# Two-stage transformer stack with mixed token mixers and mixture of experts

A Trainium2 kernel in Tile, and a series of changes to it. Each change is traced through the code, then its result is given.

The kernel runs 256 tokens, held as two row blocks in `h`, through layers of projections, token mixers, feed-forward blocks and an expert layer. `chunk` loads each weight chunk into a `raw` tile on the sync queue. ScalarE and VectorE then split it into a high part `wh` and a low part `wl`, and `mm3` sums three TensorE products of split operands in PSUM. `stream` applies each chunk to both row blocks and keeps up to `LAG` chunks pending for the second, while generator tasks interleave transposes, gating and routing. Data dependencies and the slots of the tags `raw`, `wh`, `wl`, `pc`, `ps` and `pw` order the work.

## The inputs

The reference program's inputs, by name, type and shape:

~~~text
x: float32 [1, 256, 1024]
p: float32 [2, 1, 256, 256]
ffn1_norm: float32 [2, 1024]
ffn1_w_gate: float32 [2, 1024, 2752]
ffn1_w_up: float32 [2, 1024, 2752]
ffn1_w_down: float32 [2, 2752, 1024]
mix_norm: float32 [2, 1024]
w_in: float32 [2, 1024, 7688]
m_conv_w: float32 [2, 4, 2048]
m_conv_b: float32 [2, 2048]
m_igate_b: float32 [2, 4]
m_fgate_b: float32 [2, 4]
m_out_norm: float32 [2, 1024]
a_q_norm: float32 [2, 64]
a_k_norm: float32 [2, 64]
a_sinks: float32 [2, 16]
w_branch_m: float32 [2, 1024, 1024]
w_branch_a: float32 [2, 1024, 1024]
w_out: float32 [2, 1024, 1024]
ffn2_norm: float32 [2, 1024]
ffn2_w_gate: float32 [2, 1024, 2752]
ffn2_w_up: float32 [2, 1024, 2752]
ffn2_w_down: float32 [2, 2752, 1024]
ple_norm: float32 [2, 1024]
ple_gate_w: float32 [2, 1024, 1024]
ple_proj_w: float32 [2, 256, 1024]
w_in_2: float32 [2, 1024, 3336]
conv_w_2: float32 [2, 4, 1536]
a_ln_g_2: float32 [2, 256]
a_ln_b_2: float32 [2, 256]
a_ws_2: float32 [2, 4, 128, 128]
a_bs_2: float32 [2, 4, 128]
b_a_log_2: float32 [2, 4]
b_dt_bias_2: float32 [2, 4]
b_norm_g_2: float32 [2, 128]
w_out_2: float32 [2, 1024, 1024]
ln1_g_2: float32 [2, 1024]
ln1_b_2: float32 [2, 1024]
ln2_g_2: float32 [2, 1024]
ln2_b_2: float32 [2, 1024]
ffn_w_gate_2: float32 [1, 1024, 2816]
ffn_w_up_2: float32 [1, 1024, 2816]
ffn_w_down_2: float32 [1, 2816, 1024]
moe_router_2: float32 [1, 1024, 8]
moe_w_gate_2: float32 [1, 8, 1024, 2816]
moe_w_up_2: float32 [1, 8, 1024, 2816]
moe_w_down_2: float32 [1, 8, 2816, 1024]
~~~

## The kernel

This version passes the check below. Parts that the changes do not touch are left out, as marked.

~~~python
from contextlib import ExitStack
import ml_dtypes
import numpy as np
import concourse.bass as bass
import concourse.tile as tile
from concourse import mybir
F32 = mybir.dt.float32
F32R = mybir.dt.float32r
BF16 = mybir.dt.bfloat16
I32 = mybir.dt.int32
AF = mybir.ActivationFunctionType
ALU = mybir.AluOpType
AX = mybir.AxisListType
D = 1024
T = 256
KD = D // 128
DEPTH = 2
FF1 = 2752
FF2 = 2816
EPS = 1e-6
NPIECE = 39
NROW = 6
NRAW = 4
NSPLIT = 6
LAG = 2
MIX1 = "vtvtotot"
def n_tiles(n):
    out, c = [], 0
    while n - c >= 1024 or n - c in (512, 768):
        out.append((c, 512))
        c += 512
    r = n - c
    if r > 512:
        a = (r // 2 + 127) // 128 * 128
        out += [(c, a), (c + a, r - a)]
    elif r:
        out.append((c, r))
    return out
def k_tiles(k):
    return [(c, min(128, k - c)) for c in range(0, k, 128)]
def group(s):
    return 4 if s > 256 else 8
def lay_cols(w, tiles=None):
    k, n = w.shape
    parts = []
    for c, s in tiles or n_tiles(n):
        gr = group(s)
        for g in range(0, k // 128, gr):
            m = min(gr, k // 128 - g)
            b = w[g * 128:(g + m) * 128, c:c + s].reshape(m, 128, s)
            parts.append(b.transpose(1, 0, 2).reshape(-1))
    return np.concatenate(parts)
def lay_rows(w):
    k, n = w.shape
    parts = []
    kt = k_tiles(k)
    for i in range(0, len(kt), 2):
        pair = kt[i:i + 2]
        if len(pair) == 2 and pair[1][1] == 128:
            b = w[pair[0][0]:pair[0][0] + 256].reshape(2, 128, n).transpose(1, 0, 2)
            parts.append(b.reshape(-1))
        else:
            for c, s in pair:
                parts.append(w[c:c + s].reshape(-1))
    return np.concatenate(parts)
class FT:
    def __init__(self, K, name, wide=False):
        self.K, self.name, self.wide, self.p = K, name, wide, {}
    def piece(self, i, b, t):
        key = (i, b // 2) if self.wide else (i, b // 4, t)
        if key not in self.p:
            for j in range(2):
                self.p[(j,) + key[1:]] = self.K.piece([128, 2, T] if self.wide else [128, 4, 128], F32R, self.name)
        return self.p[key]
    def blocks(self, i, b, m, t, w=128):
        p = self.piece(i, b, t)
        if self.wide:
            return p[:w, b % 2:b % 2 + m, t * 128:(t + 1) * 128]
        return p[:w, b % 4:b % 4 + m]
    def per(self):
        return 2 if self.wide else 4
    def stat(self, b, t, w=128):
        return tuple(self.blocks(i, b, 1, t, w).rearrange("p k t -> p (k t)") for i in range(2))
    def mov(self, b):
        return tuple(self.piece(i, b, 0)[:, b % 2] for i in range(2))
class Kernel:
    def __init__(self, tc, A, ctx):
        self.tc, self.nc, self.A = tc, tc.nc, A
        nc = self.nc
        pool = lambda name, bufs=1, **k: ctx.enter_context(tc.tile_pool(name=name, bufs=bufs, **k))
        self.cst = pool("cst")
        self.wp = pool("wp")
        self.sm = pool("sm")
        self.act = pool("act")
        self.pm = pool("pm", space=bass.MemoryType.PSUM)
        self.h = self.cst.tile([128, 2, D], F32, name="h")
        self.clock, self.tasks, self.count, self.depth = 0.0, [], 0, 0
    def spawn(self, gen, delay=0.0):
        self.count += 1
        t = [self.clock + delay, self.count, gen, False]
        self.tasks.append(t)
        return t
    def advance(self, t):
        self.depth += 1
        try:
            t[0] = self.clock + next(t[2])
        except StopIteration:
            t[3] = True
            self.tasks.remove(t)
        self.depth -= 1
    def step(self):
        while True:
            ready = [t for t in self.tasks if t[0] <= self.clock]
            if not ready:
                return
            self.advance(min(ready, key=lambda t: t[1]))
    def join(self, *ts):
        while not all(t[3] for t in ts):
            self.step()
            rest = [t for t in ts if not t[3]]
            if rest:
                self.clock = max(self.clock, min(t[0] for t in self.tasks))
    def mm(self, out, lhsT, rhs, start=True, stop=True):
        n = 1
        for d in out.shape[1:]:
            n *= d
        self.clock += max(n, 256) / 2400.0 if lhsT.dtype == F32R else max(n, 128) / 600.0
        return self.nc.tensor.matmul(out, lhsT, rhs, start=start, stop=stop)
    def tr(self, out, src):
        self.clock += 0.11
        return self.nc.tensor.transpose(out, src, self.ident)
    def load_consts(self):
        nc = self.nc
        self.ident = self.const("c_ident", 128)
        self.mhalf = self.cst.tile([128, 32], F32, name="mhalf")
        nc.vector.memset(self.mhalf, -0.5)
        warm = self.small([128, 1], "warm")
        nc.scalar.activation(warm, self.mhalf[:, 0:1], AF.Tanh)
    def load_consts_1(self):
        nc = self.nc
        self.identb = self.cst.tile([128, 128], BF16, name="identb")
        nc.vector.tensor_copy(self.identb, self.ident)
        self.le = self.const("c_le", 128)
        self.gt = self.const("c_gt", 128)
        self.band = self.const("c_band", 256, BF16)
        self.neg = self.band[:, 128:]
        self.ones = self.cst.tile([128, 128], F32, name="ones")
        nc.vector.memset(self.ones, 1.0)
        self.kz = [self.cst.tile([128, 2, T], F32, name=f"kz{j}") for j in range(4)]
        for p in self.kz:
            for c in range(2):
                nc.gpsimd.memset(p[64 - 64 * c:128 - 64 * c, c], 0.0)
    def load_consts_2(self):
        self.cos = self.const("c_cos", 128).rearrange("p (t d) -> p t d", t=2)
        self.sin = self.const("c_sin", 128).rearrange("p (t d) -> p t d", t=2)
        self.dmask = self.const("c_dmask", 256, BF16)
        self.dnum = self.const("c_dnum", 256, BF16)
        self.lev = self.const("c_lev", 128, BF16)
        self.levT = self.const("c_levT", 7 * 128, BF16).rearrange("p (l s) -> p l s", s=128)
        self.iota = self.const("c_iota", 256)
        self.before = self.const("c_before", 64, BF16).rearrange("p (e j) -> p e j", j=8)
    def const(self, name, n, dt=F32):
        t = self.cst.tile([128, n], dt, name=name)
        self.nc.scalar.dma_start(t, self.A[name])
        return t
    def piece(self, shape, dt=F32, name="pc"):
        return self.act.tile(shape, dt, tag="pc", name=name, bufs=NPIECE)
    def row(self, shape):
        return self.act.tile(shape, F32, tag="row", name="row", bufs=NROW)
    def t1(self, shape, name="t1", dt=F32):
        return self.act.tile(shape, dt, tag="t1", name=name, bufs=6)
    def small(self, shape, tag, bufs=1, dt=F32):
        return self.sm.tile(shape, dt, tag=tag, name=tag, bufs=bufs)
    def ps(self):
        tag = "pw" if self.depth else "ps"
        return self.pm.tile([128, 512], F32, tag=tag, name=tag, bufs=4)
    def bcast_row(self, src, n, tag=None, eng=None):
        out = []
        for c in range(0, n, 512):
            m = min(512, n - c)
            t = self.row([128, m]) if tag is None else self.small([128, m], tag)
            (eng or self.nc.scalar).dma_start(t, bass.AP(tensor=src.tensor, offset=src.offset + c, ap=[[0, 128], [1, m]]))
            out.append(t)
        return out if tag is None else out[0]
    def chunk(self, src, off, p, m, s):
        nc = self.nc
        f = m * s
        raw = self.wp.tile([128, 2048], F32, tag="raw", name="raw", bufs=NRAW)
        nc.sync.dma_start(raw[:p, :f], bass.AP(tensor=src.tensor, offset=src.offset + off, ap=[[f, p], [1, f]]))
        out = []
        step = max(1, 1024 // s)
        for j in range(0, m, step):
            n = min(step, m - j)
            wh = self.wp.tile([128, 1024], F32R, tag="wh", name="wh", bufs=NSPLIT)
            wl = self.wp.tile([128, 1024], F32R, tag="wl", name="wl", bufs=NSPLIT)
            r = raw[:p, j * s:(j + n) * s]
            nc.scalar.activation(wh[:p, :n * s], r, AF.Copy)
            nc.vector.tensor_tensor(wl[:p, :n * s], r, wh[:p, :n * s].bitcast(F32), op=ALU.subtract)
            out += [(wh[:p, i * s:(i + 1) * s], wl[:p, i * s:(i + 1) * s]) for i in range(n)]
        return out
    def chunks_cols(self, src, off, k, tiles):
        for i, (c, s) in enumerate(tiles):
            gr = group(s)
            for g in range(0, k // 128, gr):
                m = min(gr, k // 128 - g)
                w = self.chunk(src, off, 128, m, s)
                off += 128 * m * s
                yield i, [(g + j,) + w[j] for j in range(m)]
    def chunks_rows(self, src, off, k, n):
        kt = k_tiles(k)
        for i in range(0, len(kt), 2):
            pair = kt[i:i + 2]
            if len(pair) == 2 and pair[1][1] == 128:
                w = self.chunk(src, off, 128, 2, n)
                off += 256 * n
                yield [(i + j, 128) + w[j] for j in range(2)]
            else:
                for j, (c, s) in enumerate(pair):
                    w = self.chunk(src, off, s, 1, n)
                    off += s * n
                    yield [(i + j, s) + w[0]]
    def mm3(self, ps, a, b, start, stop):
        self.mm(ps, a[0], b[0], start, False)
        self.mm(ps, a[0], b[1], False, False)
        self.mm(ps, a[1], b[0], False, stop)
    def rstd(self, out, var):
        n = 1
        for s in out.shape[1:]:
            n *= s
        e = self.mhalf[:, :n]
        if len(out.shape) == 3:
            e = e.rearrange("p (a b) -> p a b", b=out.shape[2])
        self.nc.gpsimd.tensor_tensor(out, var, e, op=ALU.pow)
    def split(self, dst, b0, m, t, ps, last=128):
        nc = self.nc
        b = b0
        while b < b0 + m:
            n = min(dst.per() - b % dst.per(), b0 + m - b)
            w = 128
            if last != 128 and b + n == b0 + m:
                if n > 1:
                    n -= 1
                else:
                    w = last
            hi, lo = dst.blocks(0, b, n, t, w), dst.blocks(1, b, n, t, w)
            p3 = ps[:w, (b - b0) * 128:(b - b0 + n) * 128].rearrange("p (k t) -> p k t", t=128)
            nc.scalar.activation(hi, p3, AF.Copy)
            nc.vector.tensor_tensor(lo, p3, hi.bitcast(F32), op=ALU.subtract)
            b += n
    def to_T(self, src, n, dst, b0, t, last=128):
        ps = self.ps()
        for j in range(n):
            w = last if j == n - 1 else 128
            self.tr(ps[:w, j * 128:(j + 1) * 128], src[:, j * 128:j * 128 + w])
        self.split(dst, b0, n, t, ps, last)
    def norm_prep(self, gain, wide=False, eng=None):
# ... lines 257 to 259 left out
        def chain(t):
# ... lines 261 to 266 left out
            for c in range(2):
                xn.append(self.piece([128, 512], F32, "xn"))
                nc.vector.scalar_tensor_tensor(xn[c], self.h[:, t, c * 512:(c + 1) * 512], ss[:, 1:2], gb[c], op0=ALU.mult, op1=ALU.mult)
            yield 1.5
# ... lines 271 to 275 left out
    def raw_prep(self, wide=False):
        x = FT(self, "x", wide)
        def chain(t):
            yield 1.0
            for c in range(2):
                self.to_T(self.h[:, t, c * 512:(c + 1) * 512], 4, x, 4 * c, t)
                yield 0.0
            yield 1.0
        return self.prep(x, chain)
    def prep(self, x, chain):
        x.chain, x.task = chain, {}
        return x
    def go(self, x, t, delay=0.0):
        if x is not None:
            x.task[t] = self.spawn(x.chain(t), delay)
    def need(self, x, *ts):
        for t in ts:
            if t in getattr(x, "task", {}):
                self.join(x.task[t])
    def stream(self, chunks, n, use):
        pend = []
        for i, ch in enumerate(chunks):
            use(0, ch)
            self.step()
            pend.append(ch)
            while len(pend) > (LAG if i < LAG or i >= n - LAG else 1):
                use(1, pend.pop(0))
                self.step()
        for ch in pend:
            use(1, ch)
            self.step()
    def proj(self, x, src, off, k, tiles, evac):
        nk = k // 128
        ps = {}
        def use(t, c):
            i, ch = c
            s = tiles[i][1]
            self.need(x, t)
            if ch[0][0] == 0:
                ps[i, t] = self.ps()
            for kk, wh, wl in ch:
                self.mm3(ps[i, t][:, :s], x.stat(kk, t), (wh, wl), kk == 0, kk == nk - 1)
            if ch[-1][0] == nk - 1:
                evac(i, t, ps.pop((i, t))[:, :s])
        self.stream(self.chunks_cols(src, off, k, tiles), sum((nk + group(s) - 1) // group(s) for c, s in tiles), use)
    def proj_T(self, x, src, off, k, tiles, evac):
        self.need(x, 0, 1)
        for i, ch in self.chunks_cols(src, off, k, tiles):
            ps = self.ps()
            s = tiles[i][1]
            for c in range(0, s, 128):
                w = min(128, s - c)
                for kk, wh, wl in ch:
                    self.mm3(ps[:w, 2 * c:2 * c + T], (wh[:, c:c + w], wl[:, c:c + w]), x.mov(kk), kk == 0, kk == k // 128 - 1)
            evac(i, ps)
            self.step()
    def rows_proj(self, x, src, k, evac):
        nb = (k + 127) // 128
        ps = {}
        def use(t, ch):
            self.need(x, t)
            for kk, p, wh, wl in ch:
                if kk == 0:
                    ps[t] = [self.ps() for n in range(2)]
                if ("blk", kk, t) in getattr(x, "task", {}):
                    self.join(x.task["blk", kk, t])
                for n in range(2):
                    self.mm3(ps[t][n], x.stat(kk, t, p), (wh[:, n * 512:(n + 1) * 512], wl[:, n * 512:(n + 1) * 512]),
                             kk == 0, kk == nb - 1)
            if ch[-1][0] == nb - 1:
                evac(t, ps.pop(t))
        self.stream(self.chunks_rows(src, 0, k, D), (nb + 1) // 2 + (1 if k % 128 else 0), use)
    def ffn(self, x, gate, down, ff, evac_down):
        nc = self.nc
# ... lines 350 to 353 left out
        def chain(g, n, b, t, last):
            yield 1.2
            self.to_T(g, n, hT, b, t, last=last)
            yield 1.0
# ... lines 358 to 374 left out
    def add_h(self, scale, nxt):
        def ev(t, ps):
            for n in range(2):
                hs = self.h[:, t, n * 512:(n + 1) * 512]
                self.nc.vector.scalar_tensor_tensor(hs, ps[n], scale, hs, op0=ALU.mult, op1=ALU.add)
            self.go(nxt, t, 1.0)
        return ev
    def conv_silu2(self, out, ps, w, b):
        nc = self.nc
        y = self.t1([128, T], "cy")
        if b is None:
            nc.scalar.activation(y, ps, AF.Copy, scale=w[:, 3:4])
        else:
            nc.scalar.activation(y, ps, AF.Identity, scale=w[:, 3:4], bias=b)
# ... lines 389 to 409 left out
    def row_scale(self, ss, shape, scale, eps, tag):
        r = self.small(shape, tag, 2)
        self.nc.vector.tensor_scalar(r, ss, scale, eps, op0=ALU.mult, op1=ALU.add)
        o = self.small(shape, tag + "o", 2)
        self.rstd(o, r)
        return o
    def swa(self, za, l, haT):
# ... lines 417 to 422 left out
        def prep(t):
# ... lines 424 to 446 left out
            for j in range(4):
                for c in range(2):
                    p = slice(64 * c, 64 * c + 64)
                    nc.scalar.activation(kz[j][p, c, t * 128:(t + 1) * 128], ps[p, j * 128:(j + 1) * 128], AF.Copy, scale=gq[p, 1:2])
            for b in range(0, 8, 4):
                ps = self.ps()
# ... lines 453 to 456 left out
                for j in (0, 2):
# ... lines 458 to 460 left out
                    nc.scalar.activation(aqT[g][:, :, t * 128:(t + 1) * 128],
                                         ps[:, j * 128:(j + 2) * 128].rearrange("p (j t) -> p j t", t=128), AF.Copy, scale=gq[:, 0:1])
            yield 4.0
        pT = {}
        def unit(t, kv, u, last):
# ... lines 466 to 480 left out
            v.tensor_scalar(nm, mx, -1.0, None, op0=ALU.mult)
            v.tensor_tensor(es, sinks[:, h0:h0 + nh], mx, op=ALU.subtract)
            for j in range(nh):
                nc.scalar.activation(s[:, j], p3[:, j], AF.Exp, bias=nm[:, j:j + 1], scale=0.125, accum_out=den[:, j:j + 1])
# ... lines 485 to 503 left out
        def lane(i):
            for n, un in enumerate(units):
                if n % 2 == i:
                    yield from unit(*un)
# ... lines 508 to 512 left out
        def whole():
            ts = [self.spawn(prep(t)) for t in range(2)]
            while not all(t[3] for t in ts):
                yield 0.5
            ts = [self.spawn(lane(i), 1.5 * i) for i in range(2)]
            while not all(t[3] for t in ts):
                yield 0.5
        return whole()
    def trans_p(self, s, nh, t, pt, u):
        ps = self.ps()
        for b in range(t + 1):
            for j in range(nh):
                self.tr(ps[:, (b * nh + j) * 128:(b * nh + j + 1) * 128], s[:, j, b * 128:(b + 1) * 128])
        for b in range(t + 1):
            self.nc.scalar.activation(pt[b][:, u:u + nh], ps[:, b * nh * 128:(b + 1) * nh * 128].rearrange("p (j t) -> p j t", t=128), AF.Copy)
    def mlstm_decay(self, za, l, P, m):
# ... lines 529 to 539 left out
        G = [self.piece([128, 4, 128], F32, "G") for t in range(2)]
# ... lines 541 to 632 left out
        def ev(i, t, ps):
            za[t][i] = self.piece([128, tiles[i][1]], F32, "za")
            nc.scalar.activation(za[t][i], ps, AF.Copy)
# ... lines 636 to 647 left out
        def ev_qk(c, ps):
            qk[c // 2] = self.piece([128, 2, T], F32, "qk")
            for j in range(2):
                self.conv_silu2(qk[c // 2][:, j], ps[:, j * T:(j + 1) * T], cw[:, c + j], cw[:, c + j, 4:5])
        def ev_v(i, t, ps):
            vt[t][i] = self.piece([128, 512], F32, "vt")
            nc.scalar.activation(vt[t][i], ps, AF.Copy)
        def ev_o(i, t, ps):
            o = tho[t][i] = self.piece([128, 512], F32, "tho")
            nc.scalar.activation(o, ps, AF.Tanh, scale=0.5)
            nc.vector.scalar_tensor_tensor(o, o, 1.0, gn[i], op0=ALU.add, op1=ALU.mult)
# ... lines 659 to 671 left out
        def ev(i, t, ps):
            gates[t][i] = self.piece([128, 512], F32, "gate")
            nc.scalar.activation(gates[t][i], ps, AF.Tanh, scale=0.5)
        self.proj(x, w, off, D, t512 * 2, ev)
        self.join(swa)
        def ev(i, t, ps):
            o = gates[t][i]
            nc.vector.scalar_tensor_tensor(o, o, 1.0, ps, op0=ALU.add, op1=ALU.mult)
# ... lines 680 to 682 left out
        def chain(o, i, t):
            yield 1.5
            self.to_T(o, 4, mT, 4 * i, t)
            yield 1.0
        def ev(i, t, ps):
            o, u = gates[t][i], gates[t][2 + i]
            nc.vector.scalar_tensor_tensor(u, u, 1.0, ps, op0=ALU.add, op1=ALU.mult)
            nc.vector.tensor_tensor(o, o, u, op=ALU.add)
            task = self.spawn(chain(o, i, t))
            for j in range(4):
                mT.task["blk", 4 * i + j, t] = task
# ... lines 694 to 705 left out
        def ev(i, t, ps):
            pp[t][i] = self.piece([128, 512], F32, "pp")
            nc.scalar.activation(pp[t][i], ps, AF.Copy)
        self.proj(pT, A["ple_proj_w"][l], 0, 256, [(0, 512), (512, 512)], ev)
        def ev(t, ps):
            for n in range(2):
                h = self.h[:, t, n * 512:(n + 1) * 512]
                th = self.piece([128, 512], F32, "th")
                nc.scalar.activation(th, ps[n], AF.Tanh, scale=0.5)
                nc.vector.scalar_tensor_tensor(th, th, 1.0, pp[t][n], op0=ALU.add, op1=ALU.mult)
                nc.vector.scalar_tensor_tensor(h, th, 0.5, h, op0=ALU.mult, op1=ALU.add)
            self.go(nxt, t, 2.5)
# ... lines 718 to 746 left out
    def dilated(self, zc, yT, y0):
# ... lines 748 to 765 left out
        for t in range(2):
# ... lines 767 to 770 left out
            p3 = ps.rearrange("p (j t) -> p j t", t=128)
            nc.scalar.activation(qT[:, :, t * 128:(t + 1) * 128], p3[:, :2], AF.Copy)
            for j in range(2):
                for c in range(2):
                    p = slice(64 * c, 64 * c + 64)
                    nc.scalar.activation(kz[j][p, c, t * 128:(t + 1) * 128], p3[p, 2 + j], AF.Copy)
            yield 1.5
        def unit(t, u, pt):
# ... lines 779 to 800 left out
        def out(t, pt):
            o = self.ps()
            for j in range(2):
                for c in range(2):
                    h = 2 * j + c
                    for b in range(t + 1):
                        self.mm(o[64 * c:64 * c + 64, j * 128:(j + 1) * 128],
                                zc[b][1][:, 132 + 64 * h:132 + 64 * (h + 1)], pt[b][:, h], b == 0, b == t)
            self.split(yT, y0, 2, t, o)
        def one(t):
            pt = [self.piece([128, 4, 128], F32, "cpT") for _ in range(t + 1)]
            ts = [self.spawn(unit(t, u, pt), 1.0 * u) for u in range(0, 4, 4 // (t + 1))]
            while not all(x[3] for x in ts):
                yield 0.3
            out(t, pt)
            yield 1.0
        yield from one(0)
        yield from one(1)
    def delta_gates(self, zc, l, be, E):
# ... lines 820 to 832 left out
        G = [self.piece([128, 4, 128], F32, "dG") for _ in range(2)]
# ... lines 834 to 852 left out
    def delta(self, kqv, be, E, gates, ys):
# ... lines 854 to 861 left out
        def scales(i, o):
            sqs = []
            for g in range(2):
                sqs.append(self.piece([128, 2, T], F32, "dsq"))
                nc.scalar.activation(sqs[-1], kqv[2 * i + g], AF.Square)
            yield 2.0
# ... lines 868 to 883 left out
        def m_part(t, b):
            e = E[t] if b == t else E[2]
            ps = self.ps()
            for h in range(4):
                mm(hs(ps, h), k(h, t), k(h, b))
            M = Ms[t, b] = pc("dM")
            for h in range(4):
                v.scalar_tensor_tensor(M[:, h], hs(ps, h), row[:, t, h:h + 1], e[:, h], op0=ALU.mult, op1=ALU.mult)
        def inverse(t):
            b4 = lambda a: a[:, None, :].to_broadcast([128, 4, 128])
            M = Ms[t, t]
# ... lines 895 to 898 left out
            v.tensor_tensor(r, blk(ps), b4(self.levT[:, 0]), op=ALU.mult)
            v.tensor_tensor(r, b4(self.ident), r, op=ALU.subtract)
            yield 1.6
            for l in range(1, 7):
# ... lines 903 to 910 left out
                for h in range(4):
                    mm(hs(ps, h), tT[:, h], y[:, h])
                v.tensor_tensor(r, r, blk(ps), op=ALU.subtract)
                yield 0.9
        def a_part():
# ... lines 916 to 943 left out
        for t, b in order:
            m_part(t, b)
            yield 0.0
            if b == t:
                ts.append(self.spawn(inverse(t), 2.0))
        ts.append(self.spawn(a_part(), 1.0))
        while not all(t[3] for t in ts):
            yield 0.3
        w = []
        for t in range(2):
            vb = As["v", t]
            if t:
                ps = self.ps()
                for h in range(4):
                    mm(hs(ps, h), As["m"][:, h], w[0][:, h])
                v.tensor_tensor(vb, vb, blk(ps), op=ALU.subtract)
                yield 1.0
            ps = self.ps()
            for h in range(4):
                mm(hs(ps, h), R[t][:, h], vb[:, h])
            wt = pc("dw")
            nc.scalar.activation(wt, blk(ps), AF.Copy)
            w.append(wt)
            yield 0.8
            def out(t):
# ... lines 969 to 985 left out
    def trans4(self, a, o):
        ps = self.ps()
        for h in range(4):
            self.tr(ps[:, h * 128:(h + 1) * 128], a[:, h])
        self.nc.scalar.activation(o, ps.rearrange("p (h s) -> p h s", s=128), AF.Copy)
        return o
    def add_ln(self, g, b, nxt, out=None):
        nc, v = self.nc, self.nc.vector
        alpha = (2.0 * DEPTH) ** 0.25
        gb, bb = self.bcast_row(g, D), self.bcast_row(b, D)
        def ev(t, ps, sums=None):
            h = self.h[:, t]
            st = self.small([128, 6], "lst", 2)
            if sums is None:
                sums = st[:, 0:2]
                for n in range(2):
                    c = slice(n * 512, (n + 1) * 512)
                    v.scalar_tensor_tensor(h[:, c], h[:, c], alpha, ps[n], op0=ALU.mult, op1=ALU.add, accum_out=sums[:, n:n + 1])
            v.tensor_tensor(st[:, 2:3], sums[:, 0:1], sums[:, 1:2], op=ALU.add)
            v.tensor_scalar(st[:, 2:3], st[:, 2:3], -1.0 / D, None, op0=ALU.mult)
            junk = self.piece([128, D], BF16, "junk")
            nc.scalar.activation(junk, h, AF.Square, bias=st[:, 2:3], accum_out=st[:, 3:4])
            v.tensor_scalar(st[:, 4:5], st[:, 3:4], 1.0 / D, 1e-5, op0=ALU.mult, op1=ALU.add)
            self.rstd(st[:, 5:6], st[:, 4:5])
            for n in range(2):
                c = slice(n * 512, (n + 1) * 512)
                v.scalar_tensor_tensor(h[:, c], h[:, c], st[:, 2:3], gb[n], op0=ALU.add, op1=ALU.mult)
            for n in range(2):
                c = slice(n * 512, (n + 1) * 512)
                v.scalar_tensor_tensor(h[:, c], h[:, c], st[:, 5:6], bb[n], op0=ALU.mult, op1=ALU.add)
                if out is not None:
                    nc.sync.dma_start(out[:, t, c], h[:, c])
            self.go(nxt, t, 1.0)
        return ev
    def mix2(self, l, x, nxt):
# ... lines 1021 to 1026 left out
        def ev(i, t, ps):
            zc[t][i] = self.piece([128, 388], F32, "zc")
            nc.scalar.activation(zc[t][i], ps, AF.Copy)
        self.proj(x, w, off, D, [(0, 388), (388, 388)], ev)
        off += D * 776
# ... lines 1032 to 1035 left out
        def ev_T(c, ps):
            kqv[c // 2] = self.piece([128, 2, T], F32, "kqv")
            for j in range(2):
                self.conv_silu2(kqv[c // 2][:, j], ps[:, j * T:(j + 1) * T], cw[:, c + j], None)
            if c % 4 == 2:
                kqv["kqv"[c // 4]] = True
        def part(i):
            self.proj_T(x, w, off, D, [(0, 256), (256, 256)], lambda c, ps: ev_T(4 * i + 2 * c, ps))
        ys = [None, None]
        part(0)
        off += D * 512
        delta = self.spawn(self.delta(kqv, be, E, gates, ys), 2.0)
        K = {"ln_g": self.bcast_row(A["a_ln_g_2"][l], 256, "alg"), "ln_b": self.bcast_row(A["a_ln_b_2"][l], 256, "alb")}
        K["ws"] = self.row([128, 4, 128])
        nc.scalar.dma_start(K["ws"], A["a_ws_2"][l])
        nc.gpsimd.tensor_tensor(K["ws"], K["ws"], self.le[:, None, :].to_broadcast([128, 4, 128]), op=ALU.mult)
        K["bs"] = self.small([128, 4], "abs")
        nc.scalar.dma_start(K["bs"], A["a_bs_2"][l])
        gm = []
        def ev(i, t, ps):
            gm.append(self.spawn(self.gmlp(ps, t, K, yT, 2)))
        self.proj(x, w, off, D, [(0, 512)], ev)
        off += D * 512
        part(1)
        off += D * 512
        ng = self.bcast_row(A["b_norm_g_2"][l], 128, "dng")
        v.tensor_scalar(ng, ng, 0.5, None, op0=ALU.mult)
        zs = [None, None]
        def ev(i, t, ps):
            z = zs[t] = self.piece([128, 512], F32, "zs")
            z3 = z.rearrange("p (h d) -> p h d", d=128)
            nc.scalar.activation(z, ps, AF.Tanh, scale=0.5)
            v.scalar_tensor_tensor(z, z, 1.0, ps, op0=ALU.add, op1=ALU.mult)
            v.tensor_tensor(z3, z3, ng[:, None, :].to_broadcast([128, 4, 128]), op=ALU.mult)
        self.proj(x, w, off, D, [(0, 512)], ev)
        off += D * 512
        part(2)
        yT.task = {}
        def fin(t):
            while ys[t] is None:
                yield 0.3
            z3 = zs[t].rearrange("p (h d) -> p h d", d=128)
            yield 3.0
            v.tensor_tensor(z3, z3, ys[t], op=ALU.mult)
            yield 0.8
            self.to_T(zs[t], 4, yT, 4, t)
            yield 1.0
        fs = [self.spawn(fin(t)) for t in range(2)]
        for t in range(2):
            for b in range(8):
                yT.task["blk", b, t] = [dil, dil, gm[t], gm[t]][b] if b < 4 else fs[t]
        self.rows_proj(yT, A["w_out_2"][l], D, self.add_ln(A["ln1_g_2"][l], A["ln1_b_2"][l], nxt))
    def moe(self, x):
        nc, A, v = self.nc, self.A, self.nc.vector
        rw = self.t1([128, KD, 8], "rw")
        nc.scalar.dma_start(rw, A["moe_router_2"])
        rh = [self.t1([128, KD, 8], n, F32R) for n in ("rh", "rl")]
        v.tensor_copy(rh[0], rw)
        v.tensor_tensor(rh[1], rw, rh[0].bitcast(F32), op=ALU.subtract)
        rt = self.small([128, 3, 2, 8], "rt")
        sel, pos, cmb = [rt[:, i] for i in range(3)]
        over = self.small([128, 1], "rover", dt=I32)
        xt = [[[None] * 2 for t in range(2)] for i in range(2)]
        def tokens(t):
            while not x.task[t][3]:
                yield 0.5
            for c in range(2):
                for i in range(2):
                    xt[i][t][c] = self.piece([128, 512], F32R, "xt")
                h = self.h[:, t, c * 512:(c + 1) * 512]
                nc.scalar.activation(xt[0][t][c], h, AF.Copy)
                v.tensor_tensor(xt[1][t][c], h, xt[0][t][c].bitcast(F32), op=ALU.subtract)
                nc.scalar.activation(h, h, AF.Copy, scale=(2.0 * DEPTH) ** 0.25)
        def router():
            while not (x.task[0][3] and x.task[1][3]):
                yield 0.5
            ps = self.ps()
            for k in range(KD):
                self.mm3(ps[:8, :T], (rh[0][:, k], rh[1][:, k]), x.mov(k), k == 0, k == KD - 1)
            lT = self.t1([8, T], "lT")
            nc.scalar.activation(lT, ps[:8, :T], AF.Copy)
            yield 0.5
            ps = self.ps()
            for t in range(2):
                nc.tensor.transpose(ps[:, 8 * t:8 * t + 8], lT[:, t * 128:(t + 1) * 128], self.ident[:8, :8])
            yield 0.5
            self.route(ps[:, :16].rearrange("p (t e) -> p t e", e=8), sel, cmb)
            yield 2.5
            ps = self.ps()
            mm = self.mm
            mm(ps[:, 0:8], self.le, sel[:, 0])
            mm(ps[:, 8:16], self.ones, sel[:, 0], True, False)
            mm(ps[:, 8:16], self.le, sel[:, 1], False, True)
            mm(ps[:, 16:24], self.ones, sel[:, 0], True, False)
            mm(ps[:, 16:24], self.ones, sel[:, 1], False, True)
            v.tensor_tensor(pos, ps[:, 0:16].rearrange("p (t e) -> p t e", e=8), sel, op=ALU.mult)
            v.tensor_scalar(pos, pos, -1.0, None, op0=ALU.add)
            top = self.small([128, 2], "rtop")
            v.tensor_reduce(top[:, 0:1], ps[:, 16:24], AX.X, ALU.max)
            v.tensor_scalar(top[:, 0:1], top[:, 0:1], -128.0, 0.0, op0=ALU.add, op1=ALU.max)
# ... lines 1136 to 1141 left out
        def ev(i, t, ps):
            if i == 0:
                g[t] = self.piece([128, 512], F32, "ga")
                nc.scalar.activation(g[t], ps, AF.Silu)
            else:
                v.tensor_tensor(g[t], g[t], ps, op=ALU.mult)
        self.proj(x, A["moe_gu_2"], 0, D, n_tiles(FF2)[:1] * 2, ev)
        self.join(routed)
        sums = self.small([128, 2, 2], "sums")
# ... lines 1151 to 1177 left out
    def gather(self, xt, pos, cmb, e0, first, out, g=None):
# ... lines 1179 to 1181 left out
        for t in range(2):
            for j in range(2):
                v.tensor_scalar(s[:, t, j], self.iota[:, first:first + 128], pos[:, t, e0 + j:e0 + j + 1], None, op0=ALU.is_equal)
        nc.scalar.activation(sr, s, AF.Copy)
        yield 1.5
        if g:
# ... lines 1188 to 1192 left out
            p3 = ps.rearrange("p (b s) -> p b s", s=128)
            nc.scalar.activation(hh[0], p3, AF.Copy)
            v.tensor_tensor(hh[1], p3, hh[0].bitcast(F32), op=ALU.subtract)
            out.append(hh)
        xe = FT(self, "xe", wide=True)
        for k in range(0, KD, 2):
            for i in range(2):
                ps = self.ps()
                for kk in range(2):
                    f = (k + kk) * 128
                    for t in range(2):
                        self.mm(ps[:, kk * T:(kk + 1) * T], xt[i][t][f // 512][:, f % 512:f % 512 + 128],
                                sr[:, t].rearrange("p j s -> p (j s)"), t == 0, t == 1)
                nc.scalar.activation(xe.piece(i, k, 0), ps.rearrange("p (k s) -> p k s", k=2), AF.Copy)
            yield 0.0 if g else 3.0
        ps = self.ps()
# ... lines 1209 to 1211 left out
        sT = self.piece([128, 2, 2, 128], F32R, "ST")
        nc.scalar.activation(sT, ps.rearrange("p (j t s) -> p j t s", j=2, t=2), AF.Copy)
        ps = self.ps()
        cm = self.small([128, 2], "cm", 2)
# ... lines 1216 to 1221 left out
    def experts(self, xt, pos, cmb, first, sums, g=None):
# ... lines 1223 to 1228 left out
        def back(e, down, sT, cm):
            j = e % 2
            yh = []
            for c in range(2):
                yh.append([self.piece([128, 512], F32R, "yh") for _ in range(2)])
                nc.scalar.activation(yh[c][0], down[c], AF.Copy, scale=cm[:, j:j + 1])
                v.scalar_tensor_tensor(yh[c][1], down[c], cm[:, j:j + 1], yh[c][0].bitcast(F32), op0=ALU.mult, op1=ALU.subtract)
            yield 2.0
            for t in range(2):
# ... lines 1238 to 1247 left out
        def turn(g, nb, hh):
            yield 1.2
            ps = self.ps()
            for b in range(nb):
                self.tr(ps[:, b * 128:(b + 1) * 128], g[:, b * 128:(b + 1) * 128])
            hh += [self.piece([128, 4, 128], F32R, "hh") for _ in range(2)]
            p3 = ps[:, :nb * 128].rearrange("p (b s) -> p b s", s=128)
            nc.scalar.activation(hh[0][:, :nb], p3, AF.Copy)
            v.tensor_tensor(hh[1][:, :nb], p3, hh[0][:, :nb].bitcast(F32), op=ALU.subtract)
            yield 1.0
        def up(x, n, j, gen):
            s = tiles[n][1]
            g = self.piece([128, 512], F32, "ga")
            for m in range(2):
                ps = self.ps()
                for _ in range(KD // group(s)):
                    i, ch = next(gen)
                    for kk, wh, wl in ch:
                        self.mm3(ps[:, :s], x.stat(kk, j), (wh, wl), kk == 0, kk == KD - 1)
                    self.step()
                if m == 0:
# ... lines 1269 to 1273 left out
        def dn(n, hT, task, down, gen):
            for _ in range(tiles[n][1] // 256):
                for kk, p, wh, wl in next(gen):
                    self.join(task)
                    if kk == 0:
                        down.extend(self.ps() for _ in range(2))
                    b = kk - tiles[n][0] // 128
                    for c in range(2):
                        self.mm3(down[c], (hT[0][:, b], hT[1][:, b]), (wh[:, c * 512:(c + 1) * 512], wl[:, c * 512:(c + 1) * 512]),
                                 kk == 0, kk == FF2 // 128 - 1)
                self.step()
        prev, last = None, None
        for e in range(8):
# ... lines 1287 to 1291 left out
            n0 = 1 if g and e == 0 else 0
            gen_gu = self.chunks_cols(A["moe_gu_2"], e * size_gu + n0 * 2 * D * tiles[0][1], D, [x for x in tiles[n0:] for _ in range(2)])
            gen_dn = self.chunks_rows(A["moe_dn_2"], e * size_dn, FF2, D)
            for n in range(nt):
# ... lines 1296 to 1307 left out
    def run(self, x, out):
        nc, A = self.nc, self.A
        rows = lambda a: a.rearrange("(t p) d -> p t d", p=128)
        nc.sync.dma_start(self.h[:, 0], rows(x)[:, 0])
        self.load_consts()
        y = self.norm_prep(A["ffn1_norm"][0], eng=nc.sync)
        self.go(y, 0)
        self.need(y, 0)
        def second(x):
            nc.sync.dma_start(self.h[:, 1], rows(x)[:, 1])
            self.load_consts_1()
            yield from y.chain(1)
        y.task[1] = self.spawn(second(x), 1.0)
        x = y
        for l in range(DEPTH):
            nxt = self.norm_prep(A["mix_norm"][l], wide=True)
            self.ffn(x, A["ffn1_gu"][l], A["ffn1_dn"][l], FF1, self.add_h(0.5, nxt))
# ... lines 1325 to 1329 left out
            self.ffn(x, A["ffn2_gu"][l], A["ffn2_dn"][l], FF1, self.add_h(0.5, nxt))
            x, nxt = nxt, self.norm_prep(A["ffn1_norm"][l + 1]) if l + 1 < DEPTH else self.raw_prep(wide=True)
            self.ple(l, x, nxt)
            x = nxt
        for l in range(DEPTH):
            nxt = self.raw_prep(wide=l % 2 == 1)
            self.mix2(l, x, nxt)
# ... lines 1337 to 1347 left out
NEG = -1.0e30
def consts():
# ... lines 1350 to 1355 left out
    for l in range(7):
        b = 1 << l
        lev.append((i[:, None] // (2 * b) == i[None, :] // (2 * b)) & (i[:, None] // b % 2 == 1) & (i[None, :] // b % 2 == 0))
    lev = [m.astype(np.float32) for m in lev]
    off = 128 + i[:, None] - np.arange(256)[None, :]
# ... lines 1361 to 1366 left out
    return {
# ... lines 1368 to 1373 left out
        "c_iota": np.tile(np.arange(256, dtype=np.float32), (128, 1)),
        "c_before": half(np.tile((np.arange(8)[None, :] < np.arange(8)[:, None]).astype(np.float32).reshape(-1), (128, 1))),
# ... lines 1376 to 1418 left out
def lay_pairs(a, b, tiles):
    return np.concatenate([lay_cols(m, [t]) for t in tiles for m in (a, b)])
def lay_moe(I):
    return {
        "moe_router_2": I["moe_router_2"][0].reshape(KD, 128, 8).transpose(1, 0, 2).copy(),
        "moe_gu_2": np.concatenate([lay_pairs(a, b, n_tiles(FF2)) for a, b in zip(I["moe_w_gate_2"][0], I["moe_w_up_2"][0])]),
        "moe_dn_2": np.concatenate([lay_rows(w) for w in I["moe_w_down_2"][0]]),
    }
def layout(I):
    I = {k: np.asarray(v) for k, v in I.items()}
# ... lines 1429 to 1442 left out
def kernel(**inputs):
# ... lines 1444 to 1447 left out
    for name, a in layout(inputs).items():
        name_d = f"in_{name}_dram"
        arrays[name_d] = np.ascontiguousarray(a)
        A[name] = nc.dram_tensor(name_d, a.shape, mybir.dt.from_np(a.dtype), kind="ExternalInput").ap()
    out = nc.dram_tensor("out_0_dram", (T, D), F32, kind="ExternalOutput").ap()
# ... lines 1453 to 1457 left out
~~~

## The check

Each version is built for the chip and then run in the instruction-level simulator with its race detector on. The run must end, and the outputs must be finite and agree with the reference within bounds. A version can fail by a data race (a PSUM bank conflict among them), a semaphore race, a deadlock, NaN or inf, wrong values, a read of memory that it has not written, or a refusal by the build. The simulator fills memory that was never written with NaN and refuses most reads of bytes that still belong to an earlier tile. Tile gives a tile its slot at its first write; tiles of one tag take their slots in the order in which the code first writes them, while other ready work may be reordered; a deadlock over slots is found when the kernel is built.

## Change 1, to the kernel above

~~~diff
--- before.py
+++ after.py
@@ -23,6 +23,7 @@
 NRAW = 4
 NSPLIT = 6
 LAG = 2
+NEARLY = 4
 MIX1 = "vtvtotot"
 def n_tiles(n):
     out, c = [], 0
@@ -95,6 +96,7 @@
         self.pm = pool("pm", space=bass.MemoryType.PSUM)
         self.h = self.cst.tile([128, 2, D], F32, name="h")
         self.clock, self.tasks, self.count, self.depth = 0.0, [], 0, 0
+        self.early = {}
     def spawn(self, gen, delay=0.0):
         self.count += 1
         t = [self.clock + delay, self.count, gen, False]
@@ -185,9 +187,20 @@
     def chunk(self, src, off, p, m, s):
         nc = self.nc
         f = m * s
+        out = []
+        early = self.early.pop((src.tensor.name, src.offset + off), [])
+        for i, q in enumerate(early):
+            if i % 2 == 0:
+                wh = self.wp.tile([128, 1024], F32R, tag="wh", name="wh", bufs=NSPLIT)
+                wl = self.wp.tile([128, 1024], F32R, tag="wl", name="wl", bufs=NSPLIT)
+            w = wh[:, i % 2 * 512:i % 2 * 512 + 512], wl[:, i % 2 * 512:i % 2 * 512 + 512]
+            nc.scalar.activation(w[0], q, AF.Copy)
+            nc.vector.tensor_tensor(w[1], q, w[0].bitcast(F32), op=ALU.subtract)
+            out.append(w)
+        if out:
+            return out
         raw = self.wp.tile([128, 2048], F32, tag="raw", name="raw", bufs=NRAW)
         nc.sync.dma_start(raw[:p, :f], bass.AP(tensor=src.tensor, offset=src.offset + off, ap=[[f, p], [1, f]]))
-        out = []
         step = max(1, 1024 // s)
         for j in range(0, m, step):
             n = min(step, m - j)
@@ -198,6 +211,11 @@
             nc.vector.tensor_tensor(wl[:p, :n * s], r, wh[:p, :n * s].bitcast(F32), op=ALU.subtract)
             out += [(wh[:p, i * s:(i + 1) * s], wl[:p, i * s:(i + 1) * s]) for i in range(n)]
         return out
+    def ahead(self, src, off):
+        q = self.early[src.tensor.name, src.offset + off] = []
+        for j in range(4):
+            q.append(self.piece([128, 512], F32, "early"))
+            self.nc.sync.dma_start(q[j], bass.AP(tensor=src.tensor, offset=src.offset + off + j * 512, ap=[[2048, 128], [1, 512]]))
     def chunks_cols(self, src, off, k, tiles):
         for i, (c, s) in enumerate(tiles):
             gr = group(s)
@@ -1087,6 +1105,8 @@
         self.rows_proj(yT, A["w_out_2"][l], D, self.add_ln(A["ln1_g_2"][l], A["ln1_b_2"][l], nxt))
     def moe(self, x):
         nc, A, v = self.nc, self.A, self.nc.vector
+        for i in range(NEARLY):
+            self.ahead(A["moe_gu_2"], i * 512 * 512)
         rw = self.t1([128, KD, 8], "rw")
         nc.scalar.dma_start(rw, A["moe_router_2"])
         rh = [self.t1([128, KD, 8], n, F32R) for n in ("rh", "rl")]
~~~

At the start of `moe`, the change loads the first four chunks of `moe_gu_2` into sixteen `pc` tiles through a new `ahead`, and `chunk` splits such tiles two to a `wh`/`wl` pair instead of loading `raw`. Two things are to be checked: whether `NPIECE` slots cover the sixteen tiles and every piece first written before their last reads, and whether `ahead` and `chunk` agree on keys and columns.

`pc` has `NPIECE = 39` slots. `ahead` first writes 4 × 4 = 16 tiles, each read by one `activation` and one `tensor_tensor` in `chunk`. Beside them, until the fourth chunk is split, stand at most the pieces printed for `moe`: `x` is wide with keys `(i, b // 2)`, so 2 × 4 = 8; `xt` is 2 × 2 × 2 = 8; `g[t]` is 2. The sum is 34. `rows_proj` emits the last reads of `yT` before `moe` starts, so an early load that waits for one of those slots waits on nothing behind it.

`ahead` keys on offsets `i * 512 * 512` = 0, 262144, 524288, 786432. `chunks_cols` advances by `128 * m * s` = 128 × 4 × 512 = 262144 over two tiles of two chunks, so all four keys are popped. Tile j holds columns 512j to 512j + 511 of rows of 2048, exactly what `raw` gives weight j.

Each chunk takes two `wh` and two `wl`. `stream` holds two pending chunks and one new one, 3 × 2 = 6 = `NSPLIT`, so every split finds its slot.

Verdict: it passes the check.

Result: the version passed the check.

## Change 2, on top of change 1

~~~diff
--- before.py
+++ after.py
@@ -23,7 +23,7 @@
 NRAW = 4
 NSPLIT = 6
 LAG = 2
-NEARLY = 4
+NEARLY = 3
 MIX1 = "vtvtotot"
 def n_tiles(n):
     out, c = [], 0
~~~

The change lowers `NEARLY` from 4 to 3, so `moe` loads three chunks of `moe_gu_2` early into twelve `pc` tiles and the fourth goes through `raw`. Two things are to be checked: whether the `pc` tag has slots for those twelve tiles beside the other pieces live until `chunk` reads them, and whether the fourth chunk finds no key in `early` and is loaded whole from its own offset.

`range(NEARLY)` now gives three calls of `ahead`, 3 × 4 = 12 tiles of `pc`. Until `chunk` has read them, the other pieces printed for `moe` are at most eight of the wide `x` (2 parts × 4 block pairs), eight `xt` and two `ga`. That makes 30 of `NPIECE = 39`. The last reads of `yT` stand in `rows_proj`, ahead of `moe`, so no early load waits on code behind it.

The keys in `early` are the offsets 0, 262144 and 524288. The projection's fourth chunk is the second group of the second 512-column tile, at 3 × 262144 = 786432. `self.early.pop(..., [])` returns the empty list there, `out` stays empty, and `raw[:p, :f]` is loaded with `f` = 4 × 512 = 2048 from `src.offset + off`, the whole chunk.

That raw chunk is split with `step` = 1024 // 512 = 2 into two `wh` and two `wl`. The early chunks are paired by `i % 2`, also two of each. Two pending chunks plus a new one take 6 of `NSPLIT = 6`.

Verdict: it passes the check.

Result: the version passed the check.

## Change 3, to the kernel above

~~~diff
--- before.py
+++ after.py
@@ -95,6 +95,7 @@
         self.pm = pool("pm", space=bass.MemoryType.PSUM)
         self.h = self.cst.tile([128, 2, D], F32, name="h")
         self.clock, self.tasks, self.count, self.depth = 0.0, [], 0, 0
+        self.early = {}
     def spawn(self, gen, delay=0.0):
         self.count += 1
         t = [self.clock + delay, self.count, gen, False]
@@ -185,9 +186,17 @@
     def chunk(self, src, off, p, m, s):
         nc = self.nc
         f = m * s
+        out = []
+        for q in self.early.pop((src.tensor.name, src.offset + off), []):
+            wh = self.wp.tile([128, 1024], F32R, tag="wh", name="wh", bufs=NSPLIT)[:, :512]
+            wl = self.wp.tile([128, 1024], F32R, tag="wl", name="wl", bufs=NSPLIT)[:, :512]
+            nc.scalar.activation(wh, q, AF.Copy)
+            nc.vector.tensor_tensor(wl, q, wh.bitcast(F32), op=ALU.subtract)
+            out += [(wh, wl)]
+        if out:
+            return out
         raw = self.wp.tile([128, 2048], F32, tag="raw", name="raw", bufs=NRAW)
         nc.sync.dma_start(raw[:p, :f], bass.AP(tensor=src.tensor, offset=src.offset + off, ap=[[f, p], [1, f]]))
-        out = []
         step = max(1, 1024 // s)
         for j in range(0, m, step):
             n = min(step, m - j)
@@ -198,6 +207,11 @@
             nc.vector.tensor_tensor(wl[:p, :n * s], r, wh[:p, :n * s].bitcast(F32), op=ALU.subtract)
             out += [(wh[:p, i * s:(i + 1) * s], wl[:p, i * s:(i + 1) * s]) for i in range(n)]
         return out
+    def ahead(self, src, off):
+        q = self.early[src.tensor.name, src.offset + off] = []
+        for j in range(4):
+            q.append(self.piece([128, 512], F32, "early"))
+            self.nc.sync.dma_start(q[j], bass.AP(tensor=src.tensor, offset=src.offset + off + j * 512, ap=[[2048, 128], [1, 512]]))
     def chunks_cols(self, src, off, k, tiles):
         for i, (c, s) in enumerate(tiles):
             gr = group(s)
@@ -1084,6 +1098,9 @@
         for t in range(2):
             for b in range(8):
                 yT.task["blk", b, t] = [dil, dil, gm[t], gm[t]][b] if b < 4 else fs[t]
+        if l == DEPTH - 1:
+            for i in range(3):
+                self.ahead(A["moe_gu_2"], i * 262144)
         self.rows_proj(yT, A["w_out_2"][l], D, self.add_ln(A["ln1_g_2"][l], A["ln1_b_2"][l], nxt))
     def moe(self, x):
         nc, A, v = self.nc, self.A, self.nc.vector
~~~

Before the last layer's `rows_proj` in `mix2`, the change loads three `moe_gu_2` chunks into twelve `pc` tiles, and `chunk` later splits each tile into its own `wh` and `wl`. Two things are to be checked: whether `NSPLIT` slots hold every `wh` and `wl` that `stream` keeps pending, and whether the `pc` slots cover the early tiles and the pieces still needed by `mix2` and `moe`.

`proj` in `moe` streams two 512-column tiles of two chunks each, so `n` is 4 and the pending limit is `LAG` = 2 throughout. Code order is `use(0)` of chunk 0, `use(0)` of chunk 1, `use(0)` of chunk 2, then `use(1)` of chunk 0. Each early chunk takes four `wh`. Chunk 0 holds four, chunk 1 gets two, and its third, the seventh `wh`, finds all `NSPLIT = 6` slots held.

Chunk 0's slots free only after `use(1)` of chunk 0. That call first writes `ps[0, 1]`, and in the tag's order `ps[1, 0]` is first written before it, by `use(0)` of chunk 2. Chunk 2 needs the ninth `wh`, which is ordered after the seventh. The circle is closed.

The fourth and later chunks load into `raw`. Their splits stand behind the seventh `wh`, so four tiles fill `NRAW = 4` and the fifth load waits too. `pc` has no link in this circle: beside the 12 early tiles, `moe` prints 8 `x`, 8 `xt` and 2 `ga`, 30 of 39. The build stops in a deadlock.

Verdict: it deadlocks.

Result: the version deadlocked.

~~~text
DeadlockException: Deadlock detected!
Tile raw_17124 (needed by I-17125, InstDMACopy from kernel.py::199) is waiting for a slot of tag 'raw' (without tag= or offset=, a tile's tag is its name) of pool 'wp' (bufs=4); all of that tag's slots are held by raw_16888, raw_17056, raw_17078, raw_17102.
Tile wh_16748 (needed by I-16750, InstActivation from kernel.py::193) is waiting for a slot of tag 'wh' (without tag= or offset=, a tile's tag is its name) of pool 'wp' (bufs=6); all of that tag's slots are held by wh_16701, wh_16705, wh_16709, wh_16713, wh_16740, wh_16744.
If the tiles on a line above must be live at the same time, raise bufs= for their tag or give some of them another tag.
  line 1470, in kernel: with tile.TileContext(nc) as tc, ExitStack() as ctx:
~~~

## Change 4, to the kernel above

This one passes the check and is taken as given; later changes start from it.

~~~diff
--- before.py
+++ after.py
@@ -95,6 +95,7 @@
         self.pm = pool("pm", space=bass.MemoryType.PSUM)
         self.h = self.cst.tile([128, 2, D], F32, name="h")
         self.clock, self.tasks, self.count, self.depth = 0.0, [], 0, 0
+        self.early = {}
     def spawn(self, gen, delay=0.0):
         self.count += 1
         t = [self.clock + delay, self.count, gen, False]
@@ -185,9 +186,17 @@
     def chunk(self, src, off, p, m, s):
         nc = self.nc
         f = m * s
+        out = []
+        for q in self.early.pop((src.tensor.name, src.offset + off), []):
+            wh = self.wp.tile([128, 1024], F32R, tag="wh", name="wh", bufs=NSPLIT)[:, :512]
+            wl = self.wp.tile([128, 1024], F32R, tag="wl", name="wl", bufs=NSPLIT)[:, :512]
+            nc.scalar.activation(wh, q, AF.Copy)
+            nc.vector.tensor_tensor(wl, q, wh.bitcast(F32), op=ALU.subtract)
+            out += [(wh, wl)]
+        if out:
+            return out
         raw = self.wp.tile([128, 2048], F32, tag="raw", name="raw", bufs=NRAW)
         nc.sync.dma_start(raw[:p, :f], bass.AP(tensor=src.tensor, offset=src.offset + off, ap=[[f, p], [1, f]]))
-        out = []
         step = max(1, 1024 // s)
         for j in range(0, m, step):
             n = min(step, m - j)
@@ -198,6 +207,11 @@
             nc.vector.tensor_tensor(wl[:p, :n * s], r, wh[:p, :n * s].bitcast(F32), op=ALU.subtract)
             out += [(wh[:p, i * s:(i + 1) * s], wl[:p, i * s:(i + 1) * s]) for i in range(n)]
         return out
+    def ahead(self, src, off):
+        q = self.early[src.tensor.name, src.offset + off] = []
+        for j in range(4):
+            q.append(self.piece([128, 512], F32, "early"))
+            self.nc.sync.dma_start(q[j], bass.AP(tensor=src.tensor, offset=src.offset + off + j * 512, ap=[[2048, 128], [1, 512]]))
     def chunks_cols(self, src, off, k, tiles):
         for i, (c, s) in enumerate(tiles):
             gr = group(s)
~~~

## Change 5, on top of change 4

~~~diff
--- before.py
+++ after.py
@@ -23,6 +23,7 @@
 NRAW = 4
 NSPLIT = 6
 LAG = 2
+NEARLY = 3
 MIX1 = "vtvtotot"
 def n_tiles(n):
     out, c = [], 0
@@ -1098,6 +1099,9 @@
         for t in range(2):
             for b in range(8):
                 yT.task["blk", b, t] = [dil, dil, gm[t], gm[t]][b] if b < 4 else fs[t]
+        if l == DEPTH - 1:
+            for i in range(3):
+                self.ahead(A["moe_gu_2"], i * 262144)
         self.rows_proj(yT, A["w_out_2"][l], D, self.add_ln(A["ln1_g_2"][l], A["ln1_b_2"][l], nxt))
     def moe(self, x):
         nc, A, v = self.nc, self.A, self.nc.vector
~~~

The change adds a constant `NEARLY` and calls `ahead` for three `moe_gu_2` chunks before the last layer's `rows_proj` in `mix2`. Two things are to be checked: whether the `pc` slots suffice for the twelve early tiles alongside pieces first written before their last reads, and whether `NSPLIT` slots suffice for the one `wh` and one `wl` that `chunk` takes per early tile while `stream` holds chunks pending.

The twelve early tiles are filled from DRAM inputs and read only by the splits in `chunk`. Where those splits stand, in `moe`, `rows_proj` has already emitted its last reads of `yT`. The pieces printed there are 12 early, 8 of the wide `x`, 8 `xt` and 2 `ga`, 30 of `NPIECE = 39`. `pc` does not stop the splits.

In `chunk` the inherited loop takes one `wh` and one `wl` per early tile, four of each per chunk. `proj` has four chunks, so `stream` keeps `LAG` = 2 pending throughout, and `use(1)` of chunk 0 stands after `use(0)` of chunk 2. Chunk 0 holds four `wh`, chunk 1 two; the seventh waits on all six slots.

Chunk 0's slots need `use(1)` of chunk 0, whose `ps[0, 1]` must be first written after `ps[1, 0]`. That is written by `use(0)` of chunk 2 from the ninth `wh`, which is ordered after the seventh. Nothing in the circle can move. The raw-loaded chunks behind it cannot be split, so `NRAW = 4` tiles fill and the next `raw` load waits as well: a deadlock.

Verdict: it deadlocks.

Result: the version deadlocked.

~~~text
DeadlockException: Deadlock detected!
Tile raw_17124 (needed by I-17125, InstDMACopy from kernel.py::200) is waiting for a slot of tag 'raw' (without tag= or offset=, a tile's tag is its name) of pool 'wp' (bufs=4); all of that tag's slots are held by raw_16888, raw_17056, raw_17078, raw_17102.
Tile wh_16748 (needed by I-16750, InstActivation from kernel.py::194) is waiting for a slot of tag 'wh' (without tag= or offset=, a tile's tag is its name) of pool 'wp' (bufs=6); all of that tag's slots are held by wh_16701, wh_16705, wh_16709, wh_16713, wh_16740, wh_16744.
If the tiles on a line above must be live at the same time, raise bufs= for their tag or give some of them another tag.
  line 1471, in kernel: with tile.TileContext(nc) as tc, ExitStack() as ctx:
~~~
